# A change to a kernel

A Trainium2 kernel in Tile. Each change is traced through the code before it is run; then its result is given, and at the end why.

## The inputs

From the reference program:

~~~python
D_MODEL = 2048
BATCH = 1
SEQ = 256
DEPTH = 1
HG_HEADS = 16
HG_KDIM = 128
HG_VDIM = 128
HG_WIDTH = HG_HEADS * HG_KDIM
HG_CHUNK = 64
ATTN_GROUPS = ((128, 1), (512, 4), (2048, 16))
ATTN_HEADS_PER_GROUP = 4
HEAD_DIM = 128
ATTN_WIDTH = len(ATTN_GROUPS) * ATTN_HEADS_PER_GROUP * HEAD_DIM
ATTN_OUT = ATTN_HEADS_PER_GROUP * HEAD_DIM
ROPE_THETA = 10000.0
D_FF = 5632
CONV_WIDTH = 3
NORM_EPS = 1e-6
NEG_INF = -1e30
IN_COLS = 4 * HG_WIDTH + 3 * ATTN_WIDTH + 2 * D_MODEL
MIX_WIDTH = D_MODEL
LRU_WIDTH = MIX_WIDTH // 2
GMLP_WIDTH = MIX_WIDTH - LRU_WIDTH
IN_WIDTH = 2 * LRU_WIDTH + 2 * GMLP_WIDTH
LRU_HEADS = 8
LRU_HEAD_DIM = LRU_WIDTH // LRU_HEADS
CONV_WIDTH_2 = 4
CONV_LEFT = 2
LRU_C = 8.0
GMLP_HEADS = 8
GMLP_HEAD_DIM = GMLP_WIDTH // GMLP_HEADS
CHUNK = 128
PEER_HEADS = 8
PEER_KEYS = 128
PEER_EXPERTS = PEER_KEYS * PEER_KEYS
PEER_TOPK = 16
PEER_QDIM = 256
PEER_HALF = PEER_QDIM // 2
PEER_BLOCK = 128
EPS = 1e-6
_drawn_inputs = setup_inputs
def setup_inputs(seed=0):
    out = dict(first_inputs(seed))
    for name, value in second_inputs(seed + 1).items():
        if name != "x":
            out[name + "_2"] = value
    return out
def setup_inputs(seed=0):
    import zlib
    import numpy as np
    out = dict(_drawn_inputs(seed))
    spreads = {}
    factors = {'hg_norm_g': 3.499,
     'conv_b': 2.867,
     'lru_b_a_2': 33.788,
     'lru_b_x_2': 20.991,
     'gmlp_ln_g_2': 13.557,
     'gmlp_ln_b_2': 14.663,
     'final_norm_g_2': 7.974,
     'norm2_g': 2.683,
     'ffn_norm_g_2': 3.425}
    for name, (base, spread) in spreads.items():
        noise = np.random.default_rng([zlib.crc32(name.encode()), seed]).standard_normal(out[name].shape)
        drawn = base * np.exp(spread * noise) if base else spread * noise
        out[name] = __import__('jax').numpy.asarray(drawn.astype(out[name].dtype))
    for name, factor in factors.items():
        out[name] = (out[name] * factor).astype(out[name].dtype)
    return out
~~~

## The kernel

This version passes the check below. Parts that the changes do not touch are left out, as marked.

~~~python
import numpy as np
from contextlib import ExitStack
import concourse.bass as bass
import concourse.tile as tile
from concourse import mybir
F32 = mybir.dt.float32
F32R = mybir.dt.float32r
U32 = mybir.dt.uint32
AF = mybir.ActivationFunctionType
ALU = mybir.AluOpType
AX = mybir.AxisListType
PSUM = bass.MemoryType.PSUM
DRAM = bass.MemoryType.DRAM
T = 256
D = 2048
EPS = 1e-6
NEG = -1e30
DFF = 5632
NPAIR = DFF // 128
LEVELS = (64, 32, 16, 8, 4, 2, 1)
DILS = (1, 4, 16)
SCALE = 128 ** -0.5
VECS = [
# ... lines 24 to 27 left out
VOFF = {}
# ... lines 29 to 32 left out
NVEC = _o
def wstat(w):
    k, m = w.shape
    return np.ascontiguousarray(w.reshape(k // 128, 128, m // 128, 128).transpose(2, 1, 0, 3))
def wmov(w, n):
    k, m = w.shape
    return np.ascontiguousarray(w.reshape(k // 128, 128, m // n, n).transpose(2, 1, 0, 3))
# ... lines 40 to 86 left out
    tt = np.arange(T)[:, None]
    ss = np.arange(T)[None, :]
# ... lines 89 to 101 left out
class Build:
    def __init__(self, tc, I, out, taps=None):
        self.tc, self.nc, self.I, self.out = tc, tc.nc, I, out
        self.taps = taps or {}
        with ExitStack() as ctx:
            self.ctx = ctx
            self.run()
    def tap(self, name, ap):
        if name in self.taps:
            self.nc.sync.dma_start(self.taps[name], ap)
    def pool(self, name, bufs=1, side=None, space=None, ctx=None):
        kw = {}
        if side:
            kw["side"] = side
        if space is not None:
            kw["space"] = space
        else:
            kw["reuse_waits"] = "tile"
        return (ctx or self.ctx).enter_context(self.tc.tile_pool(name=name, bufs=bufs, **kw))
    def wload(self, src, shape):
# ... lines 122 to 125 left out
        raw = self.wp.tile([128, 1024], F32, name="raw", tag="raw", bufs=self.NRAW)
        pat = {2: "p (a b) -> p a b", 3: "p (a b c) -> p a b c"}[len(shape)]
        kw = dict(zip("abc", shape))
        rv = raw[:, :n].rearrange(pat, **kw)
        nc.sync.dma_start(rv, src)
        hi = self.wp.tile([128, 1024], F32R, name="whi", tag="whi", bufs=self.NHI)
        lo = self.wp.tile([128, 1024], F32R, name="wlo", tag="wlo", bufs=self.NLO)
        nc.scalar.copy(hi[:, :n], raw[:, :n])
        nc.vector.tensor_sub(lo[:, :n], raw[:, :n], hi[:, :n].bitcast(F32))
        return hi[:, :n].rearrange(pat, **kw), lo[:, :n].rearrange(pat, **kw)
    def mm(self, ps, pairs):
        n = len(pairs)
        for i, (a, b) in enumerate(pairs):
            self.nc.tensor.matmul(ps, a, b, start=(i == 0), stop=(i == n - 1))
    def proj(self, wsrc, X, kts, koff=0):
        ps = self.psmm()
        xh, xl = X
        n = len(kts)
        for k0 in range(0, n, 8):
            kk = kts[k0:k0 + 8]
            hi, lo = self.wload(wsrc[:, kk[0]:kk[-1] + 1, :], (len(kk), 128))
            for i, k in enumerate(kk):
                s, e = (k0 + i == 0), (k0 + i == n - 1)
                self.nc.tensor.matmul(ps[:, :T], hi[:, i], xh[:, k - koff], start=s, stop=False)
                self.nc.tensor.matmul(ps[:, :T], hi[:, i], xl[:, k - koff], start=False, stop=False)
                self.nc.tensor.matmul(ps[:, :T], lo[:, i], xh[:, k - koff], start=False, stop=e)
        return ps[:, :T]
    def projt(self, wsrc, X, n):
# ... lines 154 to 156 left out
        for k0 in range(0, 16, per):
            hi, lo = self.wload(wsrc[:, k0:k0 + per, :], (per, n))
            for i in range(per):
                k = k0 + i
                for tt, ps in enumerate((p0, p1)):
                    c = slice(tt * 128, tt * 128 + 128)
                    self.nc.tensor.matmul(ps[:, :n], xh[:, k, c], hi[:, i], start=(k == 0), stop=False)
                    self.nc.tensor.matmul(ps[:, :n], xh[:, k, c], lo[:, i], start=False, stop=False)
                    self.nc.tensor.matmul(ps[:, :n], xl[:, k, c], hi[:, i], start=False, stop=(k == 15))
        return p0[:, :n], p1[:, :n]
    def psmm(self):
        return self.ps.tile([128, 512], F32, name="mm", tag="mm", bufs=3)
    def psa(self):
        return self.ps.tile([128, 512], F32, name="pa", tag="pa", bufs=2)
    def psb(self):
        return self.ps.tile([128, 512], F32, name="pb", tag="pb", bufs=2)
    def pss(self):
        return self.ps.tile([128, 512], F32, name="pz", tag="pz", bufs=1)
    def colsum(self, ss):
        ps = self.pss()
        for tt in range(2):
            self.nc.tensor.matmul(ps[:, 2 * tt:2 * tt + 2], ss[:, tt * 128:tt * 128 + 128], self.ones2,
                                  start=True, stop=True)
        col = self.sm.tile([128, 2], F32, name="col", tag="col", bufs=4)
        self.nc.vector.tensor_copy(col, ps[:, 0:4:2])
        return col
    def pow_mh(self, out, x):
        n = x.shape[1]
        self.nc.gpsimd.tensor_tensor(out, x, self.mhalf[:, :n], op=ALU.pow)
    def rcol(self, col, n):
        t = self.sm.tile([128, 2], F32, name="rc0", tag="col", bufs=4)
        self.nc.vector.tensor_scalar(t, col, 1.0 / n, EPS, op0=ALU.mult, op1=ALU.add)
        r = self.sm.tile([128, 2], F32, name="rc", tag="rc", bufs=3)
        self.pow_mh(r, t)
        return r
    def bcast(self, col, name):
        ps = self.pss()
        for tt in range(2):
            self.nc.tensor.matmul(ps[:, tt * 128:tt * 128 + 128],
                                  col[:, tt:tt + 1].to_broadcast([128, 128]), self.ident,
                                  start=True, stop=True)
        b = self.sm.tile([128, T], F32, name=name, tag="rb", bufs=3)
        self.nc.scalar.copy(b, ps[:, :T])
        return b
    def vec(self, name, i=None, n=1):
        o, w = VOFF[name]
        if i is None:
            return self.pv[:, o:o + w]
        return self.pv[:, o + i:o + i + n]
    def split_tile(self):
        h = self.sp.tile([128, 16, T], F32R, name="sph", tag="sph")
        l = self.sp.tile([128, 16, T], F32R, name="spl", tag="spl")
        return h, l
    def split(self, X, k, src, scale=None):
        h, l = X
        if scale is None:
            self.nc.scalar.copy(h[:, k], src)
            self.nc.vector.tensor_sub(l[:, k], src, h[:, k].bitcast(F32))
        else:
            self.nc.scalar.activation(h[:, k], src, AF.Copy, scale=scale)
            self.nc.vector.scalar_tensor_tensor(l[:, k], src, scale, h[:, k].bitcast(F32),
                                                op0=ALU.mult, op1=ALU.subtract)
    def run(self):
        nc, tc = self.nc, self.tc
        self.NRAW, self.NHI, self.NLO = 5, 3, 3
        self.cp = self.pool("const")
        self.sm = self.pool("small")
        self.wp = self.pool("weights")
        self.sp = self.pool("splits", bufs=2)
        self.ps = self.pool("psum", bufs=1, space=PSUM)
        self.dr = self.pool("dram", bufs=1, space=DRAM)
        I = self.I
        self.pv = self.cp.tile([128, NVEC], F32, name="pvec")
        nc.sync.dma_start(self.pv, I["pvec"])
        self.ident = self.cp.tile([128, 128], F32, name="ident")
        self.ones2 = self.cp.tile([128, 2], F32, name="ones2")
        nc.vector.memset(self.ones2, 1.0)
        self.mhalf = self.cp.tile([128, 8], F32, name="mhalf")
        nc.vector.memset(self.mhalf, -0.5)
        self.mixer()
        self.ffn()
        self.second()
        self.peer()
    def mixer(self):
        nc, I = self.nc, self.I
        ctx = ExitStack()
        X = self.split_tile()
        O = self.split_tile()
        hgctx = ExitStack()
        at = self.pool("attn", side="right", ctx=ctx)
        hg = self.pool("hgrn", ctx=hgctx)
        self.hg = hg
        ss = self.sm.tile([128, T], F32, name="ss", tag="ss", bufs=2)
        for c in range(8):
            x = hg.tile([128, 2, T], F32, name="xin", tag="D", bufs=2)
            nc.sync.dma_start(x, I["xT"][:, 2 * c:2 * c + 2])
            sq = hg.tile([128, 2, T], F32, name="xsq", tag="M", bufs=2)
            nc.scalar.activation(sq, x, AF.Square)
            for j in range(2):
                k = 2 * c + j
                self.split(X, k, x[:, j], self.vec("norm1_g", k))
                if k == 0:
                    nc.gpsimd.tensor_copy(ss, sq[:, 0])
                else:
                    nc.gpsimd.tensor_add(ss, ss, sq[:, j])
            if c == 0:
                nc.sync.dma_start(self.ident, I["ident"])
        R = self.rcol(self.colsum(ss), D)
        Rb = self.bcast(R, "R1")
        p0 = self.vec("hg_lb_param", 0, 16)
        p1 = self.vec("hg_lb_param", 16, 16)
        pm = self.cp.tile([128, 8, 16], F32, name="lbtmp")
        nc.vector.tensor_max(pm[:, 0], p0, p1)
# ... lines 270 to 272 left out
        nc.vector.tensor_add(pm[:, 5], pm[:, 3], pm[:, 4])
        nc.vector.reciprocal(pm[:, 6], pm[:, 5])
        nc.vector.tensor_mul(pm[:, 7], pm[:, 4], pm[:, 6])
        lbc = self.cp.tile([128, 4, 16], F32, name="lbc")
# ... lines 277 to 282 left out
        hgn = self.cp.tile([128, 1], F32, name="hgn")
        nc.vector.tensor_scalar(hgn, self.vec("hg_norm_g"), 0.5, None, op0=ALU.mult)
        self.hgn = hgn
        lmask = hg.tile([128, 7, 128], F32, name="lmask")
        nc.sync.dma_start(lmask, I["lmask"])
        rmask = hg.tile([128, T], F32, name="rmask")
# ... lines 289 to 293 left out
        YB = self.attention(at, X, R, Rb)
        gt = self.pool("gates", ctx=ctx)
        ga = gt.tile([128, 16, T], F32, name="ga")
        gb = gt.tile([128, 16, T], F32, name="gb")
        for src, g in (("w_ga", ga), ("w_gb", gb)):
# ... lines 299 to 303 left out
        M = self.split_tile()
        for ob in range(16):
            pa = self.proj(I["w_pa"][ob], O, list(range(16)))
            pb = self.proj(I["w_pb"][ob], YB, list(range(4)))
            t = gt.tile([128, 2, T], F32, name="mixt", tag="mixt", bufs=2)
            nc.vector.scalar_tensor_tensor(t[:, 0], ga[:, ob], 1.0, pa, op0=ALU.add, op1=ALU.mult)
            nc.vector.scalar_tensor_tensor(t[:, 1], gb[:, ob], 1.0, pb, op0=ALU.add, op1=ALU.mult)
            nc.vector.tensor_add(t[:, 0], t[:, 0], t[:, 1])
            self.split(M, ob, t[:, 0])
        ctx.close()
        self.hp = self.pool("h")
        self.h = self.hp.tile([128, 16, T], F32, name="h")
        for c in range(2):
            nc.sync.dma_start(self.h[:, 8 * c:8 * c + 8], I["xT"][:, 8 * c:8 * c + 8])
        self.H1 = self.split_tile()
        ss = self.sm.tile([128, T], F32, name="ss1", tag="ss", bufs=2)
        for ob in range(16):
            ps = self.proj(I["w_out"][ob], M, list(range(16)))
            hk = self.h[:, ob]
            nc.vector.scalar_tensor_tensor(hk, ps, 0.5, hk, op0=ALU.mult, op1=ALU.add)
            self.split(self.H1, ob, hk, self.vec("norm2_g", ob))
            self.sumsq(ss, hk, ob)
        self.tap("h1", self.h)
        self.ss1 = ss
    def sumsq(self, ss, src, k, scale=1.0):
        sq = self.sm.tile([128, T], F32, name="sq", tag="sq", bufs=2)
        if k == 0:
            self.nc.scalar.activation(ss, src, AF.Square, scale=scale)
        else:
            self.nc.scalar.activation(sq, src, AF.Square, scale=scale)
            self.nc.gpsimd.tensor_add(ss, ss, sq)
    def hgrn_pair(self, p, X, O, R, Rb):
        nc, I, hg = self.nc, self.I, self.hg
        kts = list(range(16))
        def evac(src, tag, bufs):
            z = hg.tile([128, 2, T], F32, name=tag, tag=tag, bufs=bufs)
            for j in range(2):
                ps = self.proj(I[src][2 * p + j], X, kts)
                nc.vector.tensor_mul(z[:, j], ps, Rb)
            return z
        def tanh(z):
            t = hg.tile([128, 2, T], F32, name="th", tag="th", bufs=1)
            nc.scalar.activation(t, z, AF.Tanh, scale=0.5)
            return t
        q = evac("w_hq", "zq", 2)
        t = tanh(q)
        nc.vector.scalar_tensor_tensor(q, t, 1.0, q, op0=ALU.add, op1=ALU.mult)
        g = evac("w_hg", "zg", 2)
        t = tanh(g)
        nc.vector.scalar_tensor_tensor(g, t, 1.0, g, op0=ALU.add, op1=ALU.mult)
        v = hg.tile([128, 2, 2, 128], F32, name="hv", tag="hv", bufs=2)
        for tt, ps in enumerate(self.projt(I["w_hi"][p], X, 256)):
# ... lines 356 to 358 left out
        k = hg.tile([128, 2, T], F32, name="hk", tag="hk", bufs=2)
        G = hg.tile([128, 2, T], F32, name="hG", tag="hG", bufs=1)
# ... lines 361 to 367 left out
        A = hg.tile([128, 2, 2, 128], F32, name="hA", tag="hA", bufs=1)
        A01 = hg.tile([128, 2, 128], F32, name="hA01", tag="hA01", bufs=1)
        ps = self.psa()
        pv = ps.rearrange("p (j b t) -> p j b t", j=2, b=2)
# ... lines 372 to 377 left out
        E = hg.tile([128, 2, T], F32, name="hD", tag="D", bufs=2)
        M = hg.tile([128, 2, T], F32, name="hM", tag="M", bufs=2)
# ... lines 380 to 385 left out
        ps = self.psa()
# ... lines 387 to 389 left out
        for li, b in enumerate(LEVELS):
            E = hg.tile([128, 2, T], F32, name="hD", tag="D", bufs=2)
            M = hg.tile([128, 2, T], F32, name="hM", tag="M", bufs=2)
# ... lines 393 to 417 left out
        o = hg.tile([128, 4, 128], F32, name="ho", tag="ho", bufs=1)
        sq = hg.tile([128, 4, 128], F32, name="hsq", tag="hsq", bufs=1)
        oss = self.sm.tile([128, 3, 4], F32, name="oss", tag="oss", bufs=2)
# ... lines 421 to 430 left out
        of = hg.tile([128, 2, T], F32, name="hof", tag="hsq", bufs=1)
# ... lines 432 to 438 left out
    def attention(self, at, X, R, Rb):
        nc, I = self.nc, self.I
        cosR = at.tile([128, T], F32, name="cosR")
        sinR = at.tile([128, T], F32, name="sinR")
# ... lines 443 to 446 left out
        am0 = at.tile([128, 3, 128], F32, name="am0")
        am1 = at.tile([128, 3, 256], F32, name="am1")
        nc.sync.dma_start(am0, I["am0"])
        nc.sync.dma_start(am1, I["am1"])
        V = at.tile([128, 2, 1536], F32, name="av")
# ... lines 452 to 454 left out
        ybh = at.tile([128, 4, T], F32R, name="ybh")
        ybl = at.tile([128, 4, T], F32R, name="ybl")
        for hs in range(4):
            S0 = at.tile([128, 3, 128], F32, name="S0", tag="S0", bufs=2)
            S1 = at.tile([128, 3, 256], F32, name="S1", tag="S1", bufs=2)
            for g in range(3):
                hd = g * 4 + hs
                qk = at.tile([128, 2, T], F32, name="qk", tag="qk", bufs=2)
                for i, src in enumerate(("w_aq", "w_ak")):
                    ps = self.proj(I[src][hd], X, list(range(16)))
                    t = at.tile([128, T], F32, name="ropet", tag="ropet", bufs=2)
# ... lines 466 to 474 left out
            for tt, S in enumerate((S0, S1)):
                st = self.sm.tile([128, 4], F32, name="ast", tag="ast", bufs=2)
# ... lines 477 to 481 left out
                PT = at.tile([128, 2, 3, 128], F32, name="PT", tag="PT", bufs=1)
# ... lines 483 to 493 left out
                nc.scalar.copy(ybh[:, hs, c], po[:, :128])
                nc.vector.tensor_sub(ybl[:, hs, c], po[:, :128], ybh[:, hs, c].bitcast(F32))
        self.tap("ybh", ybh.bitcast(F32))
        return ybh, ybl
    def ffn(self):
        nc, I = self.nc, self.I
        ctx = ExitStack()
        fp = self.pool("ffn", ctx=ctx)
        R = self.rcol(self.colsum(self.ss1), D)
        Rb = self.bcast(R, "R2")
        kts = list(range(16))
        pad = []
        for i in range(4):
            z = fp.tile([128, T + 2], F32, name=f"hup{i}")
            nc.vector.memset(z[:, 0:2], 0.0)
            pad.append(z)
        cw = VOFF["conv_w"][0]
        ssf = self.sm.tile([128, T], F32, name="ssf", tag="ss", bufs=2)
        ssm = fp.tile([128, T], F32, name="ssm")
        self.gfm = self.cp.tile([128, 16], F32, name="gfm")
        nc.vector.tensor_mul(self.gfm, self.vec("norm_f_g"), self.vec("mix_norm_g_2"))
        groups = [(0, 16), (16, 16), (32, 12)]
        n = 0
        for gi, (i0, cnt) in enumerate(groups):
            ah = fp.tile([128, 16, T], F32R, name="ah", tag="ah", bufs=1)
            al = fp.tile([128, 16, T], F32R, name="al", tag="al", bufs=1)
            for ii in range(cnt):
                pr = i0 + ii
                cc = []
                for half in range(2):
# ... lines 524 to 526 left out
                    n += 1
                    nc.vector.tensor_mul(z[:, 2:], ps, Rb)
                    a = fp.tile([128, T], F32, name="cva", tag="cva", bufs=4)
                    nc.scalar.activation(a, z[:, 2:], AF.Identity, scale=self.pv[:, cw + 2 * 88 + ob:cw + 2 * 88 + ob + 1],
# ... lines 531 to 552 left out
        c = self.sm.tile([128, 4, 2], F32, name="cmx", bufs=1)
# ... lines 554 to 556 left out
        Rn = self.sm.tile([128, 2], F32, name="Rn", bufs=1)
# ... lines 558 to 566 left out
    def second(self):
        nc, I = self.nc, self.I
        ctx = ExitStack()
        sp = self.pool("blk2", ctx=ctx)
# ... lines 571 to 573 left out
        lp = sp.tile([128, 8, 16], F32, name="lamtmp")
# ... lines 575 to 587 left out
        c2 = sp.tile([128, 16], F32, name="lamc")
        nc.vector.scalar_tensor_tensor(c2, lp[:, 6], 2.0, lp[:, 7], op0=ALU.mult, op1=ALU.add)
        nc.vector.tensor_scalar(c2, c2, 4.0, None, op0=ALU.mult)
        tiny = sp.tile([128, 1], F32, name="tiny")
        nc.vector.memset(tiny, 1e-30)
        xp = sp.tile([128, T + 3], F32, name="xp0")
        xp2 = sp.tile([128, T + 3], F32, name="xp1")
# ... lines 595 to 597 left out
        xc = sp.tile([128, 8, T], F32, name="xc")
# ... lines 599 to 610 left out
        gv = sp.tile([128, 2, 1024], F32, name="gv")
# ... lines 612 to 614 left out
        hs = sp.tile([128, 8, T], F32, name="hs")
        for d in range(2):
            wa = sp.tile([128, 8, 128], F32, name="lwa", tag="lwa", bufs=1)
            wx = sp.tile([128, 8, 128], F32, name="lwx", tag="lwx", bufs=1)
            nc.sync.dma_start(wa, I["lru_wa"][:, 8 * d:8 * d + 8])
            nc.sync.dma_start(wx, I["lru_wx"][:, 8 * d:8 * d + 8])
            for hh in range(0, 8, 4):
                wt = sp.tile([128, 4, T], F32, name="lw", tag="lw", bufs=1)
                it = sp.tile([128, 4, T], F32, name="li", tag="li", bufs=1)
                st = sp.tile([128, 4, T], F32, name="ls", tag="ls", bufs=1)
                for j in range(4):
                    h = hh + j
                    u = d * 8 + h
                    ps = self.psa()
                    nc.tensor.matmul(ps[:, :T], wa[:, h], xc[:, h], start=True, stop=True)
                    nc.scalar.activation(wt[:, j], ps[:, :T], AF.Sigmoid, bias=self.vec("lru_b_a_2", u))
                    nc.scalar.activation(wt[:, j], wt[:, j], AF.Tanh, scale=c2[:, u:u + 1])
                    ps = self.psa()
                    nc.tensor.matmul(ps[:, :T], wx[:, h], xc[:, h], start=True, stop=True)
                    nc.scalar.activation(it[:, j], ps[:, :T], AF.Sigmoid, bias=self.vec("lru_b_x_2", u))
                nc.gpsimd.tensor_mul(it, it, xc[:, hh:hh + 4])
                nc.scalar.activation(st, wt, AF.Sqrt, bias=tiny)
                nc.vector.tensor_scalar(wt, wt, 1.0, None, op0=ALU.add)
                nc.vector.reciprocal(wt, wt)
                nc.gpsimd.tensor_mul(st, st, wt)
                nc.vector.scalar_tensor_tensor(it, st, 2.0, it, op0=ALU.mult, op1=ALU.mult)
                nc.vector.tensor_scalar(wt, wt, 2.0, -1.0, op0=ALU.mult, op1=ALU.add)
                for j in range(4):
                    h = hh + j
                    if d == 0:
                        nc.vector.tensor_tensor_scan(hs[:, h], wt[:, j], it[:, j], 0.0, op0=ALU.mult, op1=ALU.add)
                    else:
                        nc.vector.tensor_tensor_scan(st[:, j, ::-1], wt[:, j, ::-1], it[:, j, ::-1], 0.0,
                                                     op0=ALU.mult, op1=ALU.add)
                if d == 1:
                    nc.gpsimd.tensor_add(hs[:, hh:hh + 4], hs[:, hh:hh + 4], st)
        self.tap("hs", hs)
        lng = sp.tile([128, 1024], F32, name="lng")
        lnb = sp.tile([128, 1024], F32, name="lnb")
        bsb = sp.tile([128, 8, 128], F32, name="bsb")
        ws = sp.tile([128, 8, 128], F32, name="ws")
        for t_, n_ in ((lng, "ln_g"), (lnb, "ln_b"), (bsb.rearrange("p a b -> p (a b)"), "b_s")):
            s = I[n_]
            nc.sync.dma_start(t_, bass.AP(tensor=s.tensor, offset=s.offset, ap=[[0, 128], [1, 1024]]))
        nc.sync.dma_start(ws, I["w_s"])
        for tt in range(2):
            bs = self.sm.tile([128, 2, 6], F32, name="bst", tag="bst", bufs=2)
            ba = self.sm.tile([128, 4], F32, name="bag", tag="bag", bufs=2)
# ... lines 663 to 671 left out
        AB = self.split_tile()
        for ob in range(8):
            ps = self.proj(I["w_gr"][ob], N, kts)
            z = sp.tile([128, T], F32, name="gz", tag="gz", bufs=3)
# ... lines 676 to 679 left out
        for ob in range(8):
            ps = self.proj(I["w_gu"][ob], N, kts)
            z = sp.tile([128, T], F32, name="gz", tag="gz", bufs=3)
# ... lines 683 to 685 left out
            m = sp.tile([128, T], F32, name="gm", tag="gm", bufs=2)
            for tt in range(2):
                nc.tensor.matmul(pm[:, tt * 128:tt * 128 + 128], gv[:, tt, ob * 128:ob * 128 + 128], ws[:, ob],
                                 start=True, stop=True)
            nc.vector.tensor_add(m.rearrange("p (a b) -> p a b", a=2), pm[:, :T].rearrange("p (a b) -> p a b", a=2),
                                 bsb[:, ob:ob + 1, :].to_broadcast([128, 2, 128]))
            nc.vector.tensor_mul(z, z, m)
            self.split(AB, 8 + ob, z)
        H3 = self.split_tile()
        ss = self.sm.tile([128, T], F32, name="ss3", tag="ss", bufs=2)
        for ob in range(16):
            ps = self.proj(I["w_out2"][ob], AB, kts)
            hk = self.h[:, ob]
            nc.vector.tensor_add(hk, hk, ps)
            self.split(H3, ob, hk, self.vec("ffn_norm_g_2", ob))
            self.sumsq(ss, hk, ob)
        self.tap("h3", self.h)
        self.H3 = H3
        self.ss3 = ss
        ctx.close()
    def peer(self):
        nc, I, tc = self.nc, self.I, self.tc
# ... lines 708 to 710 left out
        gd = self.dr.tile([16, 128, 16, 8, 16], F32, name="gdram")
        R = self.rcol(self.colsum(self.ss3), D)
        Rb = self.bcast(R, "Rp")
        rctx = ExitStack()
        gp = self.pool("grid", ctx=rctx, side="right")
        tctx = ExitStack()
        rt = self.pool("route", ctx=tctx)
        iota = gp.tile([128, 128], F32, name="iota")
        nc.sync.dma_start(iota, I["iota"])
        keys = rt.tile([128, 16, 128], F32, name="keys")
        nc.sync.dma_start(keys, I["keys"])
        XN = self.split_tile()
        ijg = [gp.tile([128, 3, 8, 16], F32, name=f"ijg{tt}") for tt in range(2)]
        for h in range(8):
            ps_s = self.psa()
            psv = ps_s.rearrange("p (t q n) -> p t q n", t=2, q=2)
            for p in range(2):
                u = 2 * h + p
                ps = self.proj(I["w_q"][u], H3, kts)
                q = rt.tile([128, T], F32, name="pq", tag="pq", bufs=2)
                nc.vector.tensor_mul(q, ps, Rb)
                for tt in range(2):
                    nc.tensor.matmul(psv[:, tt, p], q[:, tt * 128:tt * 128 + 128], keys[:, u], start=True, stop=True)
            S = rt.tile([128, 2, 2, 128], F32, name="pS", tag="pS", bufs=2)
            nc.scalar.copy(S.rearrange("p a b c -> p (a b c)"), ps_s)
            top = rt.tile([128, 2, 2, 16], F32, name="top", tag="top", bufs=2)
            idx = rt.tile([128, 2, 2, 16], U32, name="idx", tag="idx", bufs=2)
# ... lines 738 to 745 left out
            idf = rt.tile([128, 2, 2, 16], F32, name="idf", tag="idf", bufs=2)
            nc.vector.tensor_copy(idf, idx)
            best = rt.tile([128, 2, 16], F32, name="best", tag="best", bufs=2)
            pos = rt.tile([128, 2, 16], U32, name="pos", tag="pos", bufs=2)
            for tt in range(2):
                c = rt.tile([128, 16, 16], F32, name="cand", tag="cand", bufs=2)
# ... lines 752 to 760 left out
            e = rt.tile([128, 2, 16], F32, name="pe", tag="pe", bufs=2)
            nc.vector.tensor_tensor(e, best, best[:, :, 0:1].to_broadcast([128, 2, 16]), op=ALU.subtract)
            es = rt.tile([128, 2, 2], F32, name="es", tag="es", bufs=2)
# ... lines 764 to 766 left out
            ab = rt.tile([128, 2, 2, 16], U32, name="ab", tag="ab", bufs=2)
            nc.vector.tensor_scalar(ab[:, 0], pos, 4, None, op0=ALU.logical_shift_right)
            nc.vector.tensor_scalar(ab[:, 1], pos, 15, None, op0=ALU.bitwise_and)
            abf = rt.tile([128, 2, 2, 16], F32, name="abf", tag="abf", bufs=2)
            nc.vector.tensor_copy(abf, ab)
            for tt in range(2):
                for w in range(2):
                    oh = rt.tile([128, 16, 16], F32, name="oh", tag="oh", bufs=2)
                    nc.vector.tensor_tensor(oh, abf[:, w, tt, :, None].to_broadcast([128, 16, 16]),
                                            iota[:, None, 0:16].to_broadcast([128, 16, 16]), op=ALU.is_equal)
                    nc.vector.tensor_tensor(oh, oh, idf[:, tt, w, None, :].to_broadcast([128, 16, 16]), op=ALU.mult)
                    nc.vector.reduce_sum(ijg[tt][:, w, h], oh, axis=AX.X)
                nc.vector.tensor_scalar(ijg[tt][:, 2, h], e[:, tt], es[:, 1, tt:tt + 1], None, op0=ALU.mult)
            for k in (2 * h, 2 * h + 1):
                xn = rt.tile([128, T], F32, name="xn", tag="xn", bufs=2)
                nc.vector.scalar_tensor_tensor(xn, self.h[:, k], self.vec("ffn_norm_g_2", k), Rb,
                                               op0=ALU.mult, op1=ALU.mult)
                self.split(XN, k, xn)
        for tt in range(2):
            self.tap(f"ijg{tt}", ijg[tt])
        tctx.close()
        pp = self.pool("peer", ctx=ctx)
        Hs = {}
        HB = [self.sp.tile([128, 16, T], F32, name=f"hid{i}", tag=("sph", "spl")[i]) for i in range(2)]
        def up(hgp):
            H = HB[hgp // 2 % 2][:, 8 * (hgp % 2):8 * (hgp % 2) + 8]
            for j in range(8):
                ps = self.proj(I["pu"][hgp * 8 + j], XN, kts)
                nc.scalar.activation(H[:, j], ps, AF.Gelu_apprx_tanh)
            Hs[hgp] = H
        def weigh(hgp):
            G = pp.tile([128, 16, 8, 16], F32, name="pG", tag="pG", bufs=1)
            nc.sync.dma_start(G.rearrange("p a b c -> p (a b c)"), gd[hgp].rearrange("p a b c -> p (a b c)"))
            H = Hs.pop(hgp)
            ah = pp.tile([128, 8, T], F32R, name="pah", tag="pah", bufs=1)
            al = pp.tile([128, 8, T], F32R, name="pal", tag="pal", bufs=1)
            for j in range(8):
                nc.vector.tensor_mul(H[:, j].rearrange("p (a b) -> p a b", a=16),
                                     H[:, j].rearrange("p (a b) -> p a b", a=16), G[:, :, j])
                self.split((ah, al), j, H[:, j])
            return ah, al
        def down(hgp, A):
            ah, al = A
            for ob in range(16):
                hi, lo = self.wload(I["pv"][hgp, ob], (8, 128))
                ps = self.psmm()
                for j in range(8):
                    nc.tensor.matmul(ps[:, :T], hi[:, j], ah[:, j], start=(j == 0), stop=False)
                    nc.tensor.matmul(ps[:, :T], hi[:, j], al[:, j], start=False, stop=False)
                    nc.tensor.matmul(ps[:, :T], lo[:, j], ah[:, j], start=False, stop=(j == 7))
                hk = self.h[:, ob]
                nc.vector.tensor_add(hk, hk, ps[:, :T])
                if hgp == 15:
                    self.sumsq(self.ss4, hk, ob)
        LAG = 3
        tr = []
        for hgp in range(LAG):
            up(hgp)
            if hgp == 0:
                for tt in range(2):
                    ps = self.psb()
                    for w in range(3):
                        nc.tensor.transpose(ps[:, w * 128:w * 128 + 128],
                                            ijg[tt][:, w].rearrange("p a b -> p (a b)"), self.ident)
                    t = gp.tile([128, 4, 128], F32, name="ijgT", tag="ijgT", bufs=2)
                    nc.scalar.copy(t[:, 0:3], ps[:, :384].rearrange("p (a b) -> p a b", a=3))
                    gh = gp.tile([128, 128], F32R, name="ghi", tag="ghi", bufs=2)
                    nc.scalar.copy(gh, ps[:, 256:384])
                    nc.vector.tensor_sub(t[:, 3], t[:, 2], gh.bitcast(F32))
                    tr.append((t, gh.bitcast(F32)))
        for tb in range(16):
            t, gh = tr[tb // 8]
            st = gp.tile([128, 128, 16], F32, name="gst", tag="gst", bufs=2)
            for t4 in range(4):
                ps = self.psb()
                for i in range(4):
                    tok = (tb % 8) * 16 + t4 * 4 + i
                    c = slice(tok, tok + 1)
                    A = gp.tile([128, 2, 128], F32R, name="gA", tag="gA", bufs=3)
                    B = gp.tile([128, 128], F32R, name="gB", tag="gB", bufs=3)
                    nc.vector.tensor_scalar(A[:, 0], iota, t[:, 0, c], gh[:, c], op0=ALU.is_equal, op1=ALU.mult)
                    nc.vector.tensor_scalar(A[:, 1], iota, t[:, 0, c], t[:, 3, c], op0=ALU.is_equal, op1=ALU.mult)
                    nc.vector.tensor_scalar(B, iota, t[:, 1, c], None, op0=ALU.is_equal)
                    nc.tensor.matmul(ps[:, i * 128:i * 128 + 128], A[:, 0], B, start=True, stop=False)
                    nc.tensor.matmul(ps[:, i * 128:i * 128 + 128], A[:, 1], B, start=False, stop=True)
                nc.scalar.copy(st[:, :, t4 * 4:t4 * 4 + 4].rearrange("p j t -> p t j"),
                               ps.rearrange("p (t j) -> p t j", t=4))
            nc.sync.dma_start(gd[:, :, tb].rearrange("g p j t -> p g (j t)"),
                              st.rearrange("p (g j) t -> p g (j t)", g=16))
        rctx.close()
        self.ss4 = self.sm.tile([128, T], F32, name="ss4", tag="ss", bufs=2)
        for hgp in range(16):
            A = weigh(hgp)
            down(hgp, A)
            if hgp + LAG < 16:
                up(hgp + LAG)
        self.tap("h4", self.h)
        R = self.rcol(self.colsum(self.ss4), D)
        Rb = self.bcast(R, "Rfin")
        for c in range(4):
            for k in range(4 * c, 4 * c + 4):
                hk = self.h[:, k]
                nc.vector.scalar_tensor_tensor(hk, hk, self.vec("final_norm_g_2", k), Rb, op0=ALU.mult, op1=ALU.mult)
            nc.sync.dma_start(self.out[:, 4 * c:4 * c + 4], self.h[:, 4 * c:4 * c + 4])
        ctx.close()
def kernel(**inputs):
    import concourse.bacc as bacc
    from concourse.bass_utils import run_bass_kernel_spmd
    arrays = host_layout(inputs)
    arrays.update(constants())
    nc = bacc.Bacc("TRN2", target_bir_lowering=False, num_devices=1)
    I = {}
    for n, a in arrays.items():
        I[n] = nc.dram_tensor("in_" + n, a.shape, mybir.dt.from_np(a.dtype), kind="ExternalInput").ap()
    out = nc.dram_tensor("out", (128, 16, T), F32, kind="ExternalOutput").ap()
    with tile.TileContext(nc) as tc:
# ... lines 883 to 887 left out
~~~

## The check

Each version is built for the chip and then run in the instruction-level simulator with its race detector on. The run must end, and the outputs must be finite and agree with the reference within bounds. A version can fail by a data race, a semaphore race, a deadlock, NaN or inf, wrong values, a read of memory that it has not written, or a refusal by the build. The simulator fills memory that was never written with NaN and refuses most reads of bytes that still belong to an earlier tile. Tile gives a tile its slot at its first write; tiles of one tag take their slots in the order in which the code first writes them, while other ready work may be reordered; a deadlock over slots is found when the kernel is built.

## Change 1, to the kernel above

~~~diff
--- before.py
+++ after.py
@@ -131,7 +131,9 @@
         hi = self.wp.tile([128, 1024], F32R, name="whi", tag="whi", bufs=self.NHI)
         lo = self.wp.tile([128, 1024], F32R, name="wlo", tag="wlo", bufs=self.NLO)
         nc.scalar.copy(hi[:, :n], raw[:, :n])
-        nc.vector.tensor_sub(lo[:, :n], raw[:, :n], hi[:, :n].bitcast(F32))
+        self.nlo += 1
+        eng = nc.gpsimd if self.nlo % self.lo_mod < self.lo_pool else nc.vector
+        eng.tensor_sub(lo[:, :n], raw[:, :n], hi[:, :n].bitcast(F32))
         return hi[:, :n].rearrange(pat, **kw), lo[:, :n].rearrange(pat, **kw)
     def mm(self, ps, pairs):
         n = len(pairs)
@@ -172,11 +174,10 @@
         return self.ps.tile([128, 512], F32, name="pb", tag="pb", bufs=2)
     def pss(self):
         return self.ps.tile([128, 512], F32, name="pz", tag="pz", bufs=1)
-    def colsum(self, ss):
+    def colsum(self, parts):
         ps = self.pss()
         for tt in range(2):
-            self.nc.tensor.matmul(ps[:, 2 * tt:2 * tt + 2], ss[:, tt * 128:tt * 128 + 128], self.ones2,
-                                  start=True, stop=True)
+            self.mm(ps[:, 2 * tt:2 * tt + 2], [(z[:, tt * 128:tt * 128 + 128], self.ones2) for z in parts])
         col = self.sm.tile([128, 2], F32, name="col", tag="col", bufs=4)
         self.nc.vector.tensor_copy(col, ps[:, 0:4:2])
         return col
@@ -219,6 +220,7 @@
     def run(self):
         nc, tc = self.nc, self.tc
         self.NRAW, self.NHI, self.NLO = 5, 3, 3
+        self.nlo, self.lo_mod, self.lo_pool = 0, 1, 0
         self.cp = self.pool("const")
         self.sm = self.pool("small")
         self.wp = self.pool("weights")
@@ -227,7 +229,6 @@
         self.dr = self.pool("dram", bufs=1, space=DRAM)
         I = self.I
         self.pv = self.cp.tile([128, NVEC], F32, name="pvec")
-        nc.sync.dma_start(self.pv, I["pvec"])
         self.ident = self.cp.tile([128, 128], F32, name="ident")
         self.ones2 = self.cp.tile([128, 2], F32, name="ones2")
         nc.vector.memset(self.ones2, 1.0)
@@ -246,22 +247,25 @@
         at = self.pool("attn", side="right", ctx=ctx)
         hg = self.pool("hgrn", ctx=hgctx)
         self.hg = hg
-        ss = self.sm.tile([128, T], F32, name="ss", tag="ss", bufs=2)
+        pc = [self.psb(), self.psb()]
         for c in range(8):
             x = hg.tile([128, 2, T], F32, name="xin", tag="D", bufs=2)
-            nc.sync.dma_start(x, I["xT"][:, 2 * c:2 * c + 2])
+            nc.scalar.dma_start(x, I["xT"][:, 2 * c:2 * c + 2])
+            if c == 0:
+                nc.scalar.dma_start(self.pv, I["pvec"])
             sq = hg.tile([128, 2, T], F32, name="xsq", tag="M", bufs=2)
-            nc.scalar.activation(sq, x, AF.Square)
+            nc.gpsimd.tensor_mul(sq, x, x)
             for j in range(2):
                 k = 2 * c + j
                 self.split(X, k, x[:, j], self.vec("norm1_g", k))
-                if k == 0:
-                    nc.gpsimd.tensor_copy(ss, sq[:, 0])
-                else:
-                    nc.gpsimd.tensor_add(ss, ss, sq[:, j])
-            if c == 0:
-                nc.sync.dma_start(self.ident, I["ident"])
-        R = self.rcol(self.colsum(ss), D)
+                for tt in range(2):
+                    nc.tensor.matmul(pc[tt][:, 0:2], sq[:, j, tt * 128:tt * 128 + 128], self.ones2,
+                                     start=(k == 0), stop=(k == 15))
+        nc.scalar.dma_start(self.ident, I["ident"])
+        col = self.sm.tile([128, 2], F32, name="xcol", tag="col", bufs=4)
+        for tt in range(2):
+            nc.vector.tensor_copy(col[:, tt:tt + 1], pc[tt][:, 0:1])
+        R = self.rcol(col, D)
         Rb = self.bcast(R, "R1")
         p0 = self.vec("hg_lb_param", 0, 16)
         p1 = self.vec("hg_lb_param", 16, 16)
@@ -316,7 +320,7 @@
         for c in range(2):
             nc.sync.dma_start(self.h[:, 8 * c:8 * c + 8], I["xT"][:, 8 * c:8 * c + 8])
         self.H1 = self.split_tile()
-        ss = self.sm.tile([128, T], F32, name="ss1", tag="ss", bufs=2)
+        ss = []
         for ob in range(16):
             ps = self.proj(I["w_out"][ob], M, list(range(16)))
             hk = self.h[:, ob]
@@ -325,13 +329,13 @@
             self.sumsq(ss, hk, ob)
         self.tap("h1", self.h)
         self.ss1 = ss
-    def sumsq(self, ss, src, k, scale=1.0):
-        sq = self.sm.tile([128, T], F32, name="sq", tag="sq", bufs=2)
-        if k == 0:
-            self.nc.scalar.activation(ss, src, AF.Square, scale=scale)
+    def sumsq(self, parts, src, k, scale=1.0):
+        sq = self.sm.tile([128, T], F32, name="sq", tag=("sq" if 0 < k < 15 else "ss"), bufs=(2 if 0 < k < 15 else 4))
+        self.nc.scalar.activation(sq, src, AF.Square, scale=scale)
+        if 0 < k < 15:
+            self.nc.gpsimd.tensor_add(parts[0], parts[0], sq)
         else:
-            self.nc.scalar.activation(sq, src, AF.Square, scale=scale)
-            self.nc.gpsimd.tensor_add(ss, ss, sq)
+            parts.append(sq)
     def hgrn_pair(self, p, X, O, R, Rb):
         nc, I, hg = self.nc, self.I, self.hg
         kts = list(range(16))
@@ -508,8 +512,7 @@
             nc.vector.memset(z[:, 0:2], 0.0)
             pad.append(z)
         cw = VOFF["conv_w"][0]
-        ssf = self.sm.tile([128, T], F32, name="ssf", tag="ss", bufs=2)
-        ssm = fp.tile([128, T], F32, name="ssm")
+        ssf, ssm = [], []
         self.gfm = self.cp.tile([128, 16], F32, name="gfm")
         nc.vector.tensor_mul(self.gfm, self.vec("norm_f_g"), self.vec("mix_norm_g_2"))
         groups = [(0, 16), (16, 16), (32, 12)]
@@ -632,19 +635,20 @@
                     ps = self.psa()
                     nc.tensor.matmul(ps[:, :T], wx[:, h], xc[:, h], start=True, stop=True)
                     nc.scalar.activation(it[:, j], ps[:, :T], AF.Sigmoid, bias=self.vec("lru_b_x_2", u))
-                nc.gpsimd.tensor_mul(it, it, xc[:, hh:hh + 4])
                 nc.scalar.activation(st, wt, AF.Sqrt, bias=tiny)
-                nc.vector.tensor_scalar(wt, wt, 1.0, None, op0=ALU.add)
-                nc.vector.reciprocal(wt, wt)
-                nc.gpsimd.tensor_mul(st, st, wt)
-                nc.vector.scalar_tensor_tensor(it, st, 2.0, it, op0=ALU.mult, op1=ALU.mult)
-                nc.vector.tensor_scalar(wt, wt, 2.0, -1.0, op0=ALU.mult, op1=ALU.add)
                 for j in range(4):
                     h = hh + j
+                    w, i, q = wt[:, j], it[:, j], st[:, j]
+                    nc.gpsimd.tensor_mul(i, i, xc[:, h])
+                    nc.vector.tensor_scalar(w, w, 1.0, None, op0=ALU.add)
+                    nc.vector.reciprocal(w, w)
+                    nc.gpsimd.tensor_mul(q, q, w)
+                    nc.vector.scalar_tensor_tensor(i, q, 2.0, i, op0=ALU.mult, op1=ALU.mult)
+                    nc.vector.tensor_scalar(w, w, 2.0, -1.0, op0=ALU.mult, op1=ALU.add)
                     if d == 0:
-                        nc.vector.tensor_tensor_scan(hs[:, h], wt[:, j], it[:, j], 0.0, op0=ALU.mult, op1=ALU.add)
+                        nc.vector.tensor_tensor_scan(hs[:, h], w, i, 0.0, op0=ALU.mult, op1=ALU.add)
                     else:
-                        nc.vector.tensor_tensor_scan(st[:, j, ::-1], wt[:, j, ::-1], it[:, j, ::-1], 0.0,
+                        nc.vector.tensor_tensor_scan(q[:, ::-1], w[:, ::-1], i[:, ::-1], 0.0,
                                                      op0=ALU.mult, op1=ALU.add)
                 if d == 1:
                     nc.gpsimd.tensor_add(hs[:, hh:hh + 4], hs[:, hh:hh + 4], st)
@@ -692,7 +696,7 @@
             nc.vector.tensor_mul(z, z, m)
             self.split(AB, 8 + ob, z)
         H3 = self.split_tile()
-        ss = self.sm.tile([128, T], F32, name="ss3", tag="ss", bufs=2)
+        ss = []
         for ob in range(16):
             ps = self.proj(I["w_out2"][ob], AB, kts)
             hk = self.h[:, ob]
@@ -719,6 +723,7 @@
         nc.sync.dma_start(iota, I["iota"])
         keys = rt.tile([128, 16, 128], F32, name="keys")
         nc.sync.dma_start(keys, I["keys"])
+        self.lo_mod, self.lo_pool = 1, 1
         XN = self.split_tile()
         ijg = [gp.tile([128, 3, 8, 16], F32, name=f"ijg{tt}") for tt in range(2)]
         for h in range(8):
@@ -779,18 +784,26 @@
                 nc.vector.tensor_scalar(ijg[tt][:, 2, h], e[:, tt], es[:, 1, tt:tt + 1], None, op0=ALU.mult)
             for k in (2 * h, 2 * h + 1):
                 xn = rt.tile([128, T], F32, name="xn", tag="xn", bufs=2)
-                nc.vector.scalar_tensor_tensor(xn, self.h[:, k], self.vec("ffn_norm_g_2", k), Rb,
-                                               op0=ALU.mult, op1=ALU.mult)
-                self.split(XN, k, xn)
+                nc.gpsimd.tensor_mul(xn, self.h[:, k], Rb)
+                self.split(XN, k, xn, self.vec("ffn_norm_g_2", k))
         for tt in range(2):
             self.tap(f"ijg{tt}", ijg[tt])
+        self.lo_mod, self.lo_pool = 1, 0
         tctx.close()
         pp = self.pool("peer", ctx=ctx)
         Hs = {}
-        HB = [self.sp.tile([128, 16, T], F32, name=f"hid{i}", tag=("sph", "spl")[i]) for i in range(2)]
-        def up(hgp):
-            H = HB[hgp // 2 % 2][:, 8 * (hgp % 2):8 * (hgp % 2) + 8]
+        HB = []
+        for i in range(2):
+            z = self.sp.tile([128, 16, T], F32, name=f"hid{i}", tag=("sph", "spl")[i])
+            HB += [z[:, 0:8], z[:, 8:16]]
+        for i in range(2):
+            z = pp.tile([128, 8, T], F32, name=f"hidx{i}")
+            HB.append(z)
+        def up(hgp, between=None):
+            H = HB[hgp % 6]
             for j in range(8):
+                if between:
+                    between(hgp, j)
                 ps = self.proj(I["pu"][hgp * 8 + j], XN, kts)
                 nc.scalar.activation(H[:, j], ps, AF.Gelu_apprx_tanh)
             Hs[hgp] = H
@@ -818,43 +831,46 @@
                 nc.vector.tensor_add(hk, hk, ps[:, :T])
                 if hgp == 15:
                     self.sumsq(self.ss4, hk, ob)
-        LAG = 3
+        LAG = 5
         tr = []
-        for hgp in range(LAG):
-            up(hgp)
-            if hgp == 0:
-                for tt in range(2):
-                    ps = self.psb()
-                    for w in range(3):
-                        nc.tensor.transpose(ps[:, w * 128:w * 128 + 128],
-                                            ijg[tt][:, w].rearrange("p a b -> p (a b)"), self.ident)
-                    t = gp.tile([128, 4, 128], F32, name="ijgT", tag="ijgT", bufs=2)
-                    nc.scalar.copy(t[:, 0:3], ps[:, :384].rearrange("p (a b) -> p a b", a=3))
-                    gh = gp.tile([128, 128], F32R, name="ghi", tag="ghi", bufs=2)
-                    nc.scalar.copy(gh, ps[:, 256:384])
-                    nc.vector.tensor_sub(t[:, 3], t[:, 2], gh.bitcast(F32))
-                    tr.append((t, gh.bitcast(F32)))
-        for tb in range(16):
-            t, gh = tr[tb // 8]
+        def turn():
+            for tt in range(2):
+                ps = self.psb()
+                for w in range(3):
+                    nc.tensor.transpose(ps[:, w * 128:w * 128 + 128],
+                                        ijg[tt][:, w].rearrange("p a b -> p (a b)"), self.ident)
+                t = gp.tile([128, 3, 128], F32, name="ijgT", tag="ijgT", bufs=2)
+                nc.scalar.copy(t, ps[:, :384].rearrange("p (a b) -> p a b", a=3))
+                tr.append(t)
+        def grid(tb):
+            t = tr[tb // 8]
             st = gp.tile([128, 128, 16], F32, name="gst", tag="gst", bufs=2)
             for t4 in range(4):
                 ps = self.psb()
                 for i in range(4):
                     tok = (tb % 8) * 16 + t4 * 4 + i
                     c = slice(tok, tok + 1)
-                    A = gp.tile([128, 2, 128], F32R, name="gA", tag="gA", bufs=3)
-                    B = gp.tile([128, 128], F32R, name="gB", tag="gB", bufs=3)
-                    nc.vector.tensor_scalar(A[:, 0], iota, t[:, 0, c], gh[:, c], op0=ALU.is_equal, op1=ALU.mult)
-                    nc.vector.tensor_scalar(A[:, 1], iota, t[:, 0, c], t[:, 3, c], op0=ALU.is_equal, op1=ALU.mult)
-                    nc.vector.tensor_scalar(B, iota, t[:, 1, c], None, op0=ALU.is_equal)
-                    nc.tensor.matmul(ps[:, i * 128:i * 128 + 128], A[:, 0], B, start=True, stop=False)
-                    nc.tensor.matmul(ps[:, i * 128:i * 128 + 128], A[:, 1], B, start=False, stop=True)
+                    A = gp.tile([128, 128], F32, name="gA", tag="gA", bufs=4)
+                    B = gp.tile([128, 128], F32, name="gB", tag="gB", bufs=4)
+                    nc.vector.tensor_scalar(A, iota, t[:, 0, c], t[:, 2, c], op0=ALU.is_equal, op1=ALU.mult)
+                    nc.gpsimd.tensor_scalar(B, iota, t[:, 1, c], None, op0=ALU.is_equal)
+                    nc.tensor.matmul(ps[:, i * 128:i * 128 + 128], A, B, start=True, stop=True)
                 nc.scalar.copy(st[:, :, t4 * 4:t4 * 4 + 4].rearrange("p j t -> p t j"),
                                ps.rearrange("p (t j) -> p t j", t=4))
             nc.sync.dma_start(gd[:, :, tb].rearrange("g p j t -> p g (j t)"),
                               st.rearrange("p (g j) t -> p g (j t)", g=16))
+        done = [0]
+        def between(hgp, j):
+            n = hgp * 8 + j
+            if n == 3:
+                turn()
+            if n >= 4 and n % 2 == 0 and done[0] < 16:
+                grid(done[0])
+                done[0] += 1
+        for hgp in range(LAG):
+            up(hgp, between)
         rctx.close()
-        self.ss4 = self.sm.tile([128, T], F32, name="ss4", tag="ss", bufs=2)
+        self.ss4 = []
         for hgp in range(16):
             A = weigh(hgp)
             down(hgp, A)
@@ -879,7 +895,7 @@
     for n, a in arrays.items():
         I[n] = nc.dram_tensor("in_" + n, a.shape, mybir.dt.from_np(a.dtype), kind="ExternalInput").ap()
     out = nc.dram_tensor("out", (128, 16, T), F32, kind="ExternalOutput").ap()
-    with tile.TileContext(nc) as tc:
+    with tile.TileContext(nc, schedule_with_timeline_sim=True) as tc:
         Build(tc, I, out)
     r = run_bass_kernel_spmd(nc, [{"in_" + n: a for n, a in arrays.items()}], core_ids=[0])
     y = np.asarray(r.results[0]["out"]).reshape(128, 16, T)
~~~

### Trace

**Step 1. The hunks in order.**
- `wload`: the `lo` subtraction may go to `nc.gpsimd`, chosen by `self.nlo`, `self.lo_mod` and `self.lo_pool`.
- `colsum`: takes a list and accumulates it through `mm`, in bank `pz`.
- `run`: sets the counters; the `pvec` load leaves this place.
- `mixer` head: squares go to gpsimd, sums to PE in two `pb` banks; loads of x, `pv` and `ident` are issued from scalar.
- `sumsq` and the `ss` lists: tag `ss` now has 4 slots; first and last squares are kept as list parts.
- `ffn`: `ssf, ssm = [], []`; one 1 KiB tile goes.
- LRU: the gate algebra becomes per head.
- `peer` route: Pool does the `lo` halves, and `xn` is formed without the gain.
- `peer` grid: `HB` becomes six buffers, LAG becomes 5, `turn`/`grid` run inside `up`, and A and B become plain F32.
- `TileContext` gets `schedule_with_timeline_sim=True`.

**Step 2. `wload`.** `self.nlo, self.lo_mod, self.lo_pool = 0, 1, 0` stands in `run` before any `wload`, so the names exist. With modulus 1 the remainder is always 0: `0 < 0` gives vector, and `0 < 1` in the route phase gives gpsimd. `raw`, `hi` and `lo` all come from `self.wp`, an SBUF pool, so Pool's ban on PSUM is not touched. The later readers are matmuls on the same tile, for which Tile makes the semaphores. The name `nlo` differs from `NLO`, so the slot count stays 3.

**Step 3. Mixer sums.** Do `pc` banks fit? The tags total 3+2+2+1 = 8 banks, and `pc` takes both `pb` slots. Trip k=0 writes `pc[0][:, 0:2]` and `pc[1][:, 0:2]` with start. Trip k=7 adds. Trip k=15 stops. The two groups are open together, but each `self.psb()` is a separate tile in its own bank, so the start of one does not clear the bits of the other. The Trainium skill's PSUM page confines the clear to the bank holding the output.

The operands are `sq` F32 [128,128] and `ones2` [128,2], memset in `run`. Column 0 of each bank is copied to `col[:, tt:tt+1]`; both columns are written before `rcol` reads them. Later `pb` users wait for the release after these copies, which depend only on the x stream.

**Step 4. Loads on the scalar queue.** Can the ACT queue block itself? Tag `D` has two slots, so the load of c=2 waits for x of c=0. The readers of that x are the gpsimd multiply, the ACT split and the DVE split. The ACT split precedes the load in trace order and needs `pv`, whose load is issued at c=0 before it. No instruction waits on a later one of the same queue. `self.pv` is first read by `self.vec("norm1_g", 0)`, after its DMA. `ident` is first read in `bcast`, again after its DMA.

**Step 5. `colsum` over two parts.** For tt=0 the order is part 0 with start, then part 1 with stop; then tt=1 does the same at columns 2:4. The tt=1 start clears the bank's bits. Were it moved between the two matmuls of tt=0, the second part would overwrite the first. Both groups lie in one tile and one bank, where Tile gives two TensorE instructions queue order. In traced order tt=0 is finished before the clear, and the clear leaves data in place. `ps[:, 0:4:2]` reads columns 0 and 2, both written.

**Step 6. `sumsq` slots.** k=0 appends a tile of tag `ss`. k=1..14 use tag `sq` and add into `parts[0]`. k=15 appends a second `ss`. So the sum is part 0 plus part 1, each square once.

Do four slots hold? ss1 takes slots 0 and 1. In `ffn` the two lists, if both run over k=0..15, take two more at k=0 and two at k=15. ss1 is consumed by `self.colsum(self.ss1)` at the start of `ffn`, so its slots return before k=15 there. No cycle appears. The lines in `ffn` that pass `ssf` and `ssm` on are left out; only their definition is printed. All printed uses of tag `ss` now say 4.

**Step 7. LRU.** `st = Sqrt(wt + tiny)` reads all of `wt` before the loop changes it. Per j: `i` times `xc[:, h]`, `w` plus 1, reciprocal, `q` times `w`, then `i = 2*q*i`, then `w = 2w-1`. That is the old sequence for each slice. For d=1 the scan writes `q` reversed after `q` was read. `hs[:, hh:hh+4]` then adds the whole `st`, whose four slices have been written. The new names do not hide `I` or `h`.

**Step 8. Route.** Formerly `xn = h*g*Rb`, split without scale. Now `xn = h*Rb`, and the gain goes in as `scale`: `hi` rounds xn·g, and `lo` is xn·g minus `hi`. The same product results. `split` already has this branch, and all operands are in SBUF.

**Step 9. Six hidden buffers.** `HB` is hid0 low, hid0 high, hid1 low, hid1 high, hidx0, hidx1. The start fills 0..4. At hgp=0, `up(5)` fills buffer 5; at hgp=1, `up(6)` fills buffer 0, read by `weigh(0)` a trip earlier. At hgp=10, `up(15)` fills buffer 3, whose old holder 9 was weighed at trip 9. hid0 takes a `sph` slot: XN holds one, and H3, last read by `w_q`, gives the other. hid1 does the same with `spl`. hidx0 and hidx1 carry separate names, as `hup{i}` do.

**Step 10. Grid schedule.** n runs 0..39. `turn` is at 3; grids are at 4, 6, ..., 34, sixteen of them. `tr` therefore has both entries before tb=0. tb=8 uses `tr[1]`. All `gd` writes are traced before `weigh(0)` reads `gd[hgp]`. Each matmul writes its 128 columns with start and stop, so the four in a bank need no accumulation. A is a one-hot times the weight in F32 and B is 0 or 1, so the old hi/lo pair is not needed. `t[:, 3]` and `gh` have no remaining reader. Pool's `tensor_scalar` reads `iota` and `t`, both SBUF; PSUM is only read by `nc.scalar.copy`.

**Step 11. Space in peer, bytes per partition.**
- weights 11·4096 = 45056
- splits 65536
- h 16384
- grid 512+3072+3072+16384+2048+2048 = 27136
- peer 24576+16384 = 40960

The sum is 195072. About 208 KiB, or 212992, is usable, which leaves 17920 for `small` and `const`. The printed `small` tags come to about 9.9 KB. `const` is about 1.4 KB plus `pvec`. `NVEC` is left out; the vectors visible by name suggest near 570 columns, about 2.3 KB. The total is near 208.7 KB, about 4 KB under the limit. In `mixer` and `second` the growth is 2 KiB, and hidden tiles prevent a total.

**Step 12. Weighing.** No fault survives. The riskiest access is the start of tt=1 in `colsum` clearing bits beside an open group, closed by the order in `for tt in range(2): self.mm(...)` within one bank. Less certain are the tight space, the scheduler switch and Pool writing F32R, on which the Trainium skill does not say. The forecast is that the version will pass.

Verdict before the run: it passes the check (chance of passing: 79 in 100).

### Result

The version passed the check.

## Why change 1 passed

A near version deadlocked:

~~~text
DeadlockException: Deadlock detected!
Tile xin_121 (needed by I-122, InstDMACopy from kernel.py::253) is waiting for a slot of tag 'D' of pool 'hgrn' (bufs=2); all of that tag's slots are held by xin_105, xin_113.
Tile xsq_107 (needed by I-108, InstTensorTensor from kernel.py::257) is waiting for a slot of tag 'M' of pool 'hgrn' (bufs=2); all of that tag's slots are held by xsq_91, xsq_99.
Tile whi_411 (needed by I-413, InstTensorCopy from kernel.py::133) is waiting for a slot of tag 'whi' (without tag= or offset=, a tile's tag is its name) of pool 'weights' (bufs=3); all of that tag's slots are held by whi_251, whi_313, whi_379.
[cut]
~~~

From that version to this one (the hunks that bear on the fault; 3 others are left out):

~~~diff
--- before.py
+++ after.py
@@ -248,5 +248,5 @@
         hg = self.pool("hgrn", ctx=hgctx)
         self.hg = hg
-        ss = []
+        pc = [self.psb(), self.psb()]
         for c in range(8):
             x = hg.tile([128, 2, T], F32, name="xin", tag="D", bufs=2)
@@ -259,7 +259,12 @@
                 k = 2 * c + j
                 self.split(X, k, x[:, j], self.vec("norm1_g", k))
-                ss.append(sq[:, j])
+                for tt in range(2):
+                    nc.tensor.matmul(pc[tt][:, 0:2], sq[:, j, tt * 128:tt * 128 + 128], self.ones2,
+                                     start=(k == 0), stop=(k == 15))
         nc.scalar.dma_start(self.ident, I["ident"])
-        R = self.rcol(self.colsum(ss), D)
+        col = self.sm.tile([128, 2], F32, name="xcol", tag="col", bufs=4)
+        for tt in range(2):
+            nc.vector.tensor_copy(col[:, tt:tt + 1], pc[tt][:, 0:1])
+        R = self.rcol(col, D)
         Rb = self.bcast(R, "R1")
         p0 = self.vec("hg_lb_param", 0, 16)
~~~

The mixer's first loop is where it could most easily have broken. Each of eight trips writes a new `xsq` tile under tag `M` with `bufs=2`, so an `xsq` must see its last reader before the tile two trips later can be written. The line that keeps this right is `nc.tensor.matmul(pc[tt][:, 0:2], sq[:, j, ...], self.ones2, ...)`, inside the loop: the last readers of each `sq` are four matmuls of its own trip. The sums live on in the two `pb` banks of `pc`, not in SBUF.

The near version had `ss.append(sq[:, j])` and read all parts only in `self.colsum(ss)` after the loop. All eight squares then had to live at once in two slots. The message shows it: `xsq_107` waits for tag `M`, held by `xsq_91` and `xsq_99`. Without its multiply the x tiles are not released, so `xin_121` waits for tag `D`, held by `xin_105` and `xin_113`. The `whi_411` line is likely a consequence, since the projections read all of `X`, whose later splits need x tiles that could not be loaded.

The deciding rule is in the kernel's code (`bufs=2`, the place of the last read), and the message confirms it. The near version gave no program, so nothing reached a chip.

The trace in hindsight. The forecast was right. The deciding place was only half reached. Step 3 followed the matmuls into `pc`, and step 4 ran the slots of tag `D`, but neither ran tag `M`: the Pool multiply of c=2 needs the `sq` slot of c=0, which the in-loop matmuls free. Step 12 ranked `colsum` as the riskiest access instead. Recounted: eight banks, 16 grids at n=4 to 34, buffer reuse modulo 6 and 195072 bytes all hold. Step 6 rested on left-out `ffn` lines, and step 11 on a guess at `NVEC`. The pass settles, for build and simulator, the doubts on space, the scheduler switch and Pool writing F32R; on the chip these were not run.

To carry over. When a running sum becomes a set of parts or matmuls, count for each rotating tag how many tiles must live until their last read and compare that with `bufs`; parts read after the loop in two passes, as in `colsum`, where tt=0 is finished over all parts before tt=1, need one slot per trip.
